# A change to a kernel

A Trainium2 kernel in raw Bass. Each change is traced through the code before it is run; then its result is given, and at the end why.

## The inputs

From the reference program:

~~~python
D_MODEL = 1024
BATCH = 1
SEQ = 1024
DEPTH = 2
GRID_W = 64
CTX_LEN = 256
N_EVEN = (DEPTH + 1) // 2
N_ODD = DEPTH // 2
D_FF = -(-(8 * D_MODEL) // (3 * 256)) * 256
NORM_EPS = 1e-6
D_HY = D_MODEL // 2
HY_ORDER = 2
HY_SHORT = 3
HY_EMB = 33
HY_BANDS = (HY_EMB - 1) // 2
HY_FILTER_ORDER = 64
HY_FAST_DECAY = 0.3
HY_SLOW_DECAY = 1.5
HY_TARGET = 1e-2
MLA_HEADS = 8
MLA_NOPE = 64
MLA_ROPE = 32
MLA_V = 64
MLA_Q_RANK = 384
MLA_KV_RANK = 256
MLA_SCALE = (MLA_NOPE + MLA_ROPE) ** -0.5
ROPE_AXIS = MLA_ROPE // 2
ROPE_BASE = 10000.0
Q_BLOCK = 128
EVEN_IN = (HY_ORDER + 1) * D_HY + MLA_Q_RANK + MLA_KV_RANK + MLA_ROPE
EVEN_MIX = D_HY + MLA_HEADS * MLA_V
D_RNN = 1280
RG_BLOCKS = 10
RG_BW = D_RNN // RG_BLOCKS
RG_CONV = 4
RG_C = 8.0
kernel_name = 'hybrid_hyena_mla_rglru_flow_block'
~~~

The reference program's inputs, by name, type and shape:

~~~text
x: float32 [1, 1024, 1024]
c: float32 [1, 1024]
ctx: float32 [1, 256, 1024]
c_ctx: float32 [1024]
ada_w: float32 [2, 1024, 6144]
ada_b: float32 [2, 6144]
norm1_g: float32 [2, 1024]
norm2_g: float32 [2, 1024]
ffn_w_in: float32 [2, 1024, 5632]
ffn_w_out: float32 [2, 2816, 1024]
ev_w_in: float32 [1, 1024, 2208]
hy_short_w: float32 [1, 3, 1536]
hy_short_b: float32 [1, 1536]
hy_w1: float32 [1, 33, 64]
hy_b1: float32 [1, 64]
hy_w2: float32 [1, 64, 64]
hy_b2: float32 [1, 64]
hy_w3: float32 [1, 64, 1024]
hy_freq: float32 [1, 64]
hy_bias: float32 [1, 2, 512]
mla_q_norm_g: float32 [1, 384]
mla_w_uq: float32 [1, 384, 768]
mla_kv_norm_g: float32 [1, 256]
mla_w_ukv: float32 [1, 256, 1024]
mla_qk_g_q: float32 [1, 96]
mla_qk_g_k: float32 [1, 96]
ev_w_out: float32 [1, 1024, 1024]
rg_w_in: float32 [1, 1024, 2560]
rg_conv_w: float32 [1, 4, 1280]
rg_conv_b: float32 [1, 1280]
rg_w_a: float32 [1, 2, 10, 128, 128]
rg_b_a: float32 [1, 2, 1280]
rg_w_x: float32 [1, 2, 10, 128, 128]
rg_b_x: float32 [1, 2, 1280]
rg_lambda: float32 [1, 2, 1280]
rg_w_out: float32 [1, 1280, 1024]
~~~

## The kernel

This version passes the check below. Parts that the changes do not touch are left out, as marked.

~~~python
import math
from contextlib import ExitStack, contextmanager
import numpy as np
import concourse.bass as bass
from concourse import mybir
F32 = mybir.dt.float32
F32R = mybir.dt.float32r
ACT = mybir.ActivationFunctionType
ALU = mybir.AluOpType
AX_X = mybir.AxisListType.X
P = 128
D = 1024
KT = D // P
LAT, CTX = 1024, 256
T = LAT + CTX
NT = T // P
# ... lines 17 to 21 left out
D_HY = 512
CT = D_HY // P
# ... lines 24 to 30 left out
HID_F = 64
EMB = 33
GRID_W = 64
BANK = 512
CHUNKS = {T: [(0, 512), (512, 512), (1024, 256)], LAT: [(0, 512), (512, 512)]}
N_LAT, R_LAT, M_LAT = 1536, 12, 8
N_CTX, R_CTX, M_CTX = 384, 3, 2
# ... lines 38 to 46 left out
TAB = _n * P
YO_LAT = {1: 0, 2: 256, 3: 512, 4: 768, 5: 1024, 0: 1280, 6: 1408}
YO_CTX = {4: 0, 0: 256}
JOBS = [("lat", 0), ("lat", 1), ("ctx", 0), ("ctx", 1)]
BASE = 16512
C0 = 0
SS0 = 2000
WS = KT * P
W0 = SS0 + T
S0 = W0 + 2 * WS
X0 = S0 + 4 * WS
H0 = X0 + KT * T
R0 = H0 + 2 * KT * T
END = (229368 - BASE) // 32 * 8
ATT0 = END - 4 * T
# ... lines 62 to 68 stand in the diff
    _at += -(-_len // 8) * 8
assert _at <= SS0
class Phase:
    def __init__(self, name, pairs, uses):
        self.name, self.pairs, self.uses = name, pairs, uses
FFN_PAIRS = GROUPS * 3
# ... lines 75 to 78 left out
for _p in PHASES:
    _p.w0, _p.a0, _p.last = _w, _a, _p is PHASES[-1]
    _w += _p.pairs
# ... lines 82 to 84 left out
class Steps:
    def __init__(self, eng, sem):
        self.eng, self.sem, self.n, self.extra = eng, sem, 0, 0
# ... lines 88 to 92 left out
    def settle(self):
        self.eng.wait_ge(self.sem, self.extra + self.n)
    @contextmanager
    def loop(self, count, per):
        before = self.n
# ... lines 98 to 102 left out
class Kernel:
    def __init__(self, nc, ctx, dram):
        self.nc, self.ctx, self.d, self.placed = nc, ctx, dram, {}
        self.bank = ctx.enter_context(nc.psum_tensor("bank", [P, 8, BANK], F32))
        self.acc = [self.bank[:, 3 * s:3 * s + 3, :].rearrange("p b n -> p (b n)") for s in range(2)]
        self.w = [self.at(f"w_raw{s}", W0 + s * WS, [P, WS]) for s in range(2)]
        self.w_hi = [self.at(f"w_hi{s}", S0 + 2 * s * WS, [P, WS], F32R) for s in range(2)]
        self.w_lo = [self.at(f"w_lo{s}", S0 + (2 * s + 1) * WS, [P, WS], F32R) for s in range(2)]
        self.x = self.at("x", X0, [P, KT, T])
        self.h_hi = self.at("h_hi", H0, [P, KT, T], F32R)
        self.h_lo = self.at("h_lo", H0 + KT * T, [P, KT, T], F32R)
        self.ss = self.at("ss", SS0, [P, T])
# ... lines 115 to 121 stand in the diff
        self.w_full = [self.sem(f"weights_landed{s}") for s in range(2)]
        self.split_hi = [self.sem(f"weights_hi{s}") for s in range(2)]
        self.split_lo = [self.sem(f"weights_lo{s}") for s in range(2)]
        self.half_done, self.hi_ready, self.h_mid = self.sem("half_done"), self.sem("hi_ready"), self.sem("h_mid")
        self.acc_full = [self.sem(f"sums_ready{s}") for s in range(2)]
# ... lines 127 to 132 left out
    def at(self, name, word, shape, dt=F32):
        key = (word, tuple(shape), str(dt))
        if key not in self.placed:
            self.placed[key] = self.nc.alloc_sbuf_tensor_at(name, shape, dt, offset=BASE + 4 * word)
        return self.placed[key]
    def sem(self, name):
        return self.ctx.enter_context(self.nc.semaphore(name))
# ... lines 140 to 146 left out
def load_weights(k, e, ph):
    with e.Fori(0, ph.pairs - 1 if ph.last else ph.pairs) as i:
# ... lines 149 to 151 left out
def split_hi(k, e, s, pair, sem, count):
    e.wait_ge(k.w_full[s], pair * 16 + 16)
    e.wait_ge(sem, count)
    e.activation(k.w_hi[s][:, :], k.w[s][:, :], ACT.Copy).then_inc(k.split_hi[s], 1)
def split_lo(k, e, s, pair):
    e.wait_ge(k.split_hi[s], pair + 1)
    e.tensor_tensor(k.w_lo[s][:, :], k.w[s][:, :], k.w_hi[s][:, :].bitcast(F32), ALU.subtract
                    ).then_inc(k.split_lo[s], 1)
def product(k, e, s, out, kt, rhs, tokens, at=0, stride=P, first=True, last=True, ready=None, base=0):
    for kk in range(kt):
        if ready:
            e.wait_ge(ready, base + kk + 1)
        hi, lo = rhs(kk)
# ... lines 165 to 171 left out
def item(k, e, s, pair, use, rhs, tokens, ready=None, base=0):
    e.wait_ge(k.split_lo[s], pair + 1)
# ... lines 174 to 176 left out
class Norm:
# ... lines 178 to 199 left out
    def vector(self, k, e, steps):
        t = self.tiles
        e.wait_ge(k.stat_full, self.n + 1)
        e.tensor_scalar(k.stat[:, 0:t], k.bank[:, 6, 0:t], 1.0 / D, EPS, ALU.mult, ALU.add).then_inc(k.ms_ready, 1)
# ... lines 204 to 209 left out
        def low(kk):
            e.wait_ge(k.hi_ready, self.h_base + kk + 1)
            e.tensor_tensor(k.h_lo[:, kk, 0:self.tokens], self.xr[:, kk % 2, 0:self.tokens],
                            k.h_hi[:, kk, 0:self.tokens].bitcast(F32), ALU.subtract).then_inc(k.h_ready, 1)
# ... lines 214 to 221 left out
    def scalar(self, k, e):
# ... lines 223 to 225 left out
        for c, (c0, m) in enumerate(self.chunks):
            e.wait_ge(k.bc_full, self.bcs + c + 1)
            e.activation(self.rr[:, c0:c0 + m], k.bank[:, 7 - c % 2, 0:m], ACT.Copy).then_inc(k.rr_ready, 1)
# ... lines 229 to 307 left out
def butterfly_lat(e, steps, x, y, t):
    def add(o, a, b, lag=0):
# ... lines 310 to 312 left out
    def fma(o, a, c, b, op=ALU.add, lag=0):
        steps(e.scalar_tensor_tensor(out=o, in0=a, scalar=c, in1=b, op0=ALU.mult, op1=op), lag)
# ... lines 315 to 341 left out
    fma(y[:, 10], t[:, 6], -S3, t[:, 4], lag=2)
    fma(y[:, 3], t[:, 7], -S3, t[:, 5], ALU.subtract, 3)
    fma(y[:, 11], t[:, 7], S3, t[:, 5], ALU.subtract)
def butterfly_ctx(e, steps, x, y):
    steps(e.tensor_tensor(y[:, 0], x[:, 0], x[:, 1], ALU.add))
    steps(e.scalar_tensor_tensor(out=y[:, 2], in0=x[:, 1], scalar=-0.5, in1=x[:, 0], op0=ALU.mult, op1=ALU.add))
# ... lines 348 to 361 left out
def inverse(e, tab, ys, r, pos, ct, out):
    c = TI[r]
    re, im = (ys[:, 2 * pos + n, ct * P:(ct + 1) * P] for n in range(2))
# ... lines 365 to 369 left out
def prologue(k):
    nc, d = k.nc, k.d
    Q = H0
    hw = k.at("hw", Q, [P, NT, D_HY])
    xh = k.at("f_xh", Q + 5120, [P, 12, D_HY])
    spec = k.at("f_spec", Q + 11264, [P, 14, D_HY])
    tab = k.at("f_tab", Q + 18432, [P, TAB])
    win = k.at("window", Q + 20864, [P, NT, D_HY])
    arg = k.at("f_arg", Q + 25984, [P, T])
    tmp = k.at("f_tmp", Q + 27264, [P, T])
    zin = k.at("f_z", Q + 28544, [P, T])
# ... lines 381 to 392 stand in the diff
    C3 = float(np.float32(TWO_PI - C1 - C2))
    MAGIC = 1.5 * 2.0 ** 23
    PI = float(np.nextafter(np.float32(math.pi), np.float32(0)))
    landed, w3_landed, mm_full, arg_ready = k.sem("f_landed"), k.sem("f_w3_landed"), k.sem("f_sums"), k.sem("f_arg")
    sin_ready, steps_sem, tile_full, hw_ready = k.sem("f_sin"), k.sem("f_steps"), k.sem("f_tile"), k.sem("f_hw")
    xh_ready, spec_full, spec_read, stored = k.sem("f_xh"), k.sem("f_spec"), k.sem("f_spec_read"), k.sem("f_stored")
# ... lines 399 to 401 left out
    before = [sum(npos[p] for p, _ in jobs[:j]) for j in range(5)]
    with nc.Block() as block:
        @block.sync
        def _(e):
            e.dma_start(zin[0:EMB, :], d["filter_z"]).then_inc(landed, 16)
            e.dma_start(w12[0:EMB, 0:HID_F], d["hy_w1"]).then_inc(landed, 16)
            e.dma_start(w12[0:HID_F, HID_F:2 * HID_F], d["hy_w2"]).then_inc(landed, 16)
            e.dma_start(k.mlp[0:HID_F, :], d["mlp"]).then_inc(landed, 16)
            e.dma_start(k.cc[:, :], d["cc"]).then_inc(vectors_landed, 16)
# ... lines 411 to 416 stand in the diff
            e.dma_start(tab[:, :], d["tab_f"]).then_inc(tab_landed, 16)
# ... lines 418 to 423 stand in the diff
        def _(e):
            for s in range(2):
                e.sem_inc(k.acc_free[s], 1)
                e.sem_inc(k.acc_full[s], 1)
            e.wait_ge(landed, 64)
            for c, n in CHUNKS[T]:
                mm = e.matmul(k.acc[0][0:HID_F, c:c + n], w12[0:EMB, 0:HID_F], zin[0:EMB, c:c + n], start=True, stop=True)
# ... lines 431 to 434 left out
            for c, n in CHUNKS[T]:
                mm = e.matmul(k.acc[0][0:HID_F, c:c + n], w12[0:HID_F, HID_F:2 * HID_F], tmp[0:HID_F, c:c + n],
# ... lines 437 to 440 left out
            for order in range(2):
                for t in range(NT):
                    g = order * NT + t
                    if g >= 2:
                        e.wait_ge(hw_ready, g - 1)
                    e.matmul(k.bank[:, 6 + g % 2, :], tmp[0:HID_F, t * P:(t + 1) * P],
                             w3[0:HID_F, order * D_HY:(order + 1) * D_HY], start=True, stop=True).then_inc(tile_full, 1)
                ada.products(k, e, 4)
                if order == 0:
                    e.wait_ge(tab_landed, 16)
                for j in (2 * order, 2 * order + 1):
                    part = jobs[j][0]
                    e.wait_ge(xh_ready, j + 1)
                    residues, spread = (ORDER_LAT, SPREAD_LAT) if part == "lat" else (ORDER_CTX, SPREAD_CTX)
                    for pos, r in enumerate(residues):
                        g = before[j] + pos
# ... lines 457 to 459 left out
                        forward(e, k, tab, xh, r, spread[r], k.bank[:, b, :], k.bank[:, b + 1, :]).then_inc(spec_full, 1)
                        if part == "lat" and pos in (2, 4):
# ... lines 462 to 464 left out
        def _(e):
# ... lines 466 to 474 left out
            def reduce_angle(sums, n):
                rows = slice(0, HID_F)
                e.wait_ge(mm_full, n + 1)
                steps(e.tensor_scalar(arg[rows, :], sums[rows, 0:T], k.mlp[rows, n:n + 1], k.mlp[rows, 2:3], ALU.add, ALU.mult))
                steps(e.tensor_scalar(tmp[rows, :], arg[rows, :], 1.0 / TWO_PI, MAGIC, ALU.mult, ALU.add))
                steps(e.tensor_scalar(tmp[rows, :], tmp[rows, :], MAGIC, None, ALU.subtract))
# ... lines 481 to 485 left out
            reduce_angle(k.acc[0], 1)
            e.wait_ge(win_landed, 16)
            for order in range(2):
                for t in range(NT):
                    g = order * NT + t
# ... lines 491 to 496 stand in the diff
                if j:
                    e.wait_ge(spec_full, before[j])
                    e.wait_ge(stored, 16 * j)
                butterfly_lat(e, steps, hw[:, 0:M_LAT], xh, spec[:, 0:10])
                e.sem_inc(xh_ready, 1)
                e.wait_ge(spec_full, before[j + 1])
                butterfly_ctx(e, steps, hw[:, M_LAT:NT], xh)
                e.sem_inc(xh_ready, 1)
# ... lines 505 to 507 left out
        def _(e):
            e.wait_ge(vectors_landed, 48)
            e.wait_ge(padded, 1)
            e.activation(k.silu_c[:, :].rearrange("p (k w) -> p k w", w=32)[:, :, 0:2],
                         k.cc[:, :].rearrange("p (k w) -> p k w", w=2), ACT.Silu).then_inc(silu_ready, 1)
# ... lines 513 to 517 left out
            for n in range(2):
                e.wait_ge(arg_ready, n + 1)
                e.activation(tmp[0:HID_F, :], arg[0:HID_F, :], ACT.Sin).then_inc(sin_ready, 1)
# ... lines 521 to 525 left out
            for j, (part, order) in enumerate(jobs):
                if part == "lat":
# ... lines 528 to 530 left out
                for pos in range(npos[part]):
                    g = before[j] + pos
                    e.wait_ge(spec_full, g + 1)
                    b = 2 * (g % 2)
                    e.activation(spec[:, 2 * pos:2 * pos + 2, :], k.bank[:, b:b + 2, :], ACT.Copy).then_inc(spec_read, 1)
# ... lines 536 to 538 left out
                e.dma_start(d["spec_" + part][order], spec[:, 0:2 * npos[part], :]).then_inc(stored, 16)
# ... lines 540 to 542 left out
        def _(e):
            e.memset(k.silu_c[:, :], 0.0).then_inc(padded, 1)
            for s in range(2):
                e.sem_inc(ada.stored[s], 1)
            e.memset(k.ss[:, :], 0.0).then_inc(cleared, 1)
            e.wait_ge(cleared, 1)
            for kk in range(KT):
                e.wait_ge(k.sq_ready, kk + 1)
                e.tensor_tensor(k.ss[:, :], k.ss[:, :], sq[:, kk % 2, :], ALU.add).then_inc(k.ss_done, 1)
                e.wait_ge(k.ss_done, kk + 1)
    k.sqs += KT
def even_in(k):
# ... lines 555 to 559 left out
    centre, done, steps_sem, stored = k.sem("tap1"), k.sem("conv3_done"), k.sem("conv3_steps"), k.sem("u_stored")
    uc_free = k.sem("uc_free")
    w0, a0 = ph.w0, ph.a0
    HP = 6
    taps = k.hy_w[:, :].rearrange("p (m t) -> p m t", t=3)
    with nc.Block() as block:
        @block.sync
        def _(e):
            load_weights(k, e, ph)
        @block.tensor
        def _(e):
            norm.tensor(k, e)
            with e.Fori(0, ph.pairs) as i:
                for s in range(2):
                    item(k, e, s, i + w0, i + a0, k.rhs_h, T, ready=k.h_ready, base=norm.h_base)
        @block.scalar
        def _(e):
            norm.scalar(k, e)
            split_hi(k, e, 0, w0, k.acc_full[0], 1)
            with e.Fori(0, HP) as i:
                for s in range(2):
                    split_hi(k, e, 1 - s, i + (w0 + s), k.acc_full[1 - s], i + (a0 + 1 + s))
                    e.wait_ge(k.acc_full[s], full(i + a0))
                    e.wait_ge(uc_free, i * 2 + (s + 1))
                    e.activation(uc[:, s, :], k.acc[s][:, 0:T], ACT.Identity, scale=taps[:, i * 2 + s, 1:2],
                                 bias=k.hy_b[:, bass.ds(i * 2 + s, 1)]).then_inc(centre, 1)
            for j in range(LT + 1):
                s, pair = j % 2, HP + j // 2
                if j < LT:
                    split_hi(k, e, 1 - s, w0 + pair + s, k.acc_full[1 - s], a0 + pair + 1 + s)
                e.wait_ge(k.acc_full[s], full(a0 + pair))
                if j < LT:
                    e.activation(lat[:, j, :], k.acc[s][:, 0:T], ACT.Copy).then_inc(k.acc_free[s], 1)
                else:
                    e.activation(rope[0:ROPE, :], k.acc[s][0:ROPE, 0:T], ACT.Copy).then_inc(k.acc_free[s], 1)
        @block.vector
        def _(e):
# ... lines 597 to 599 left out
            with steps.loop(HP, 6) as i:
                for s in range(2):
                    split_lo(k, e, 1 - s, i + (w0 + s))
                    e.wait_ge(centre, i * 2 + (s + 1))
# ... lines 604 to 615 left out
                    e.sem_inc(done, 1)
# ... lines 617 to 619 left out
        def _(e):
            e.sem_inc(uc_free, 2)
            with e.Fori(0, HP) as i:
                for s in range(2):
                    e.wait_ge(done, i * 2 + (s + 1))
                    e.dma_start(d["u"][i * 2 + s], uc[:, s, :]).then_inc(stored, 16)
                    e.wait_ge(stored, i * 32 + (16 * s + 16))
                    e.sem_inc(uc_free, 1)
# ... lines 628 to 634 left out
def latents(k):
# ... lines 636 to 649 left out
    at = R0 + 8000
# ... lines 651 to 673 left out
    with nc.Block() as block:
        @block.sync
        def _(e):
            for t, name in ((wq, "w_uq"), (wkv, "w_ukv"), (cos, "cos"), (sin, "sin")):
                e.dma_start(t[:, :, :], d[name]).then_inc(landed, 16)
            e.dma_start(gq[:, :], d["gq"]).then_inc(landed, 16)
            e.dma_start(gk[:, :], d["gk"]).then_inc(landed, 16)
            e.wait_ge(landed, 96)
        @block.gpsimd
        def _(e):
            with e.Fori(0, NT // 2) as i:
                for s in range(2):
                    e.wait_ge(freed[s], i * 2 + 2)
                    e.tensor_copy(lcur[:, s, :, :], lat[:, :, bass.ds(i * 256 + s * P, P)]).then_inc(cur[s], 1)
                    e.tensor_copy(rcur[0:ROPE, s, :], rope[0:ROPE, bass.ds(i * 256 + s * P, P)]).then_inc(cur[s], 1)
# ... lines 689 to 719 left out
        def _(e):
            with e.Fori(0, NT // 2) as i:
# ... lines 722 to 724 left out
                for s in range(2):
# ... lines 726 to 730 left out
                    e.activation(sqr[:, :], k.bank[:, 4 * s + 1, 384:384 + ROPE], ACT.Square).then_inc(hsq, 1)
# ... lines 732 to 741 left out
        def _(e):
            for s in range(2):
                e.sem_inc(freed[s], 2)
            steps = Steps(e, steps_sem)
            e.wait_ge(landed, 96)
            for kk in range(3):
                e.tensor_scalar(wq[:, kk, :], wq[:, kk, :], k.g_lat[:, kk:kk + 1], None, ALU.mult).then_inc(folded, 1)
            for kk in range(2):
                e.tensor_scalar(wkv[:, kk, :], wkv[:, kk, :], k.g_lat[:, 3 + kk:4 + kk], None, ALU.mult).then_inc(folded, 1)
            with steps.loop(NT // 2, 48) as i:
                for s in range(2):
# ... lines 753 to 755 left out
                    e.tensor_scalar(st[:, 1:2], k.bank[:, 4 * s, 386:387], 1.0 / KV_RANK, EPS, ALU.mult, ALU.add).then_inc(ms, 1)
# ... lines 757 to 780 left out
                    for x, out, tmp1, tmp2, n in ((q[:, :, NOPE:QD], q[:, :, NOPE:QD], t1[:, :, :], t2[:, :, :], HEADS),
# ... lines 782 to 785 left out
                        for a in range(2):
                            pick = lambda y, b: y.rearrange("p h (g c) -> p h g c", g=2)[:, :, :, 8 * b:8 * b + 8]
# ... lines 788 to 791 left out
                    e.tensor_copy(kk_[:, :, NOPE:QD], kout[:, :, :].to_broadcast([P, HEADS, ROPE])).then_inc(tok, 1)
# ... lines 793 to 797 left out
def attention(k):
# ... lines 799 to 838 left out
    with nc.Block() as block:
        @block.gpsimd
        def _(e):
            for h in range(2):
                e.tensor_copy(qcur[0:QD, h, :], qT[0:QD, h, :]).then_inc(q_ready, 1)
            with e.Fori(0, TURNS - 1) as i:
                for hp in range(2):
                    e.wait_ge(s_full, i * N + (hp * NT + NT))
                    e.tensor_copy(qcur[0:QD, hp, :], qT[0:QD, i * 2 + (hp + 2), :]).then_inc(q_ready, 1)
        @block.tensor
        def _(e):
            e.sem_inc(pv_out, 2)
            e.sem_inc(t_read, 2)
# ... lines 852 to 895 left out
        def _(e):
# ... lines 897 to 914 left out
            e.sem_inc(inverse_ready, 2)
# ... lines 916 to 919 left out
        def _(e):
# ... lines 921 to 926 left out
            def body(t, ends):
                for n in range(N):
# ... lines 929 to 932 left out
                    for g, (g0, m) in enumerate(groups(keys)):
                        e.wait_ge(t_full, t.group(n) + (g + 1))
                        e.activation(pT[:, n % 2, g0:g0 + m, :].rearrange("p a b -> p (a b)"),
                                     k.bank[:, 6 + (G[n] + g) % 2, 0:m * P], ACT.Copy).then_inc(t_read, 1)
            exps(Turn(0), 0)
            turns(e, body)
            for t in range(NT):
                e.wait_ge(aT_full, t + 1)
                e.activation(attT[:, :, t * P:(t + 1) * P], k.bank[:, t % 8, :].rearrange("p (f c) -> p f c", c=P),
                             ACT.Copy).then_inc(aT_read, 1)
def hyena(k):
    nc, d = k.nc, k.d
    at, CH = X0, D_HY // 2
    xh = [k.at(f"h_xh{h}", at + h * 14 * CH, [P, 14, CH]) for h in range(2)]
    yr = [k.at(f"h_yr{h}", at + h * 14 * CH, [P, 2, 1536]) for h in range(2)]
    ys = [k.at(f"h_ys{h}", at + 7168 + h * 14 * CH, [P, 14, CH]) for h in range(2)]
    spec = k.at("h_spec", at + 14336, [P, 14, D_HY])
    gate = k.at("h_gate", at + 21504, [P, CT, T])
    zt = [k.at(f"h_zt{h}", at + 26624 + h * M_LAT * CH, [P, M_LAT, CH]) for h in range(2)]
    cv = [k.at(f"h_cv{h}", at + 26624 + h * M_LAT * CH, [P, 2, LAT]) for h in range(2)]
    z = k.at("h_z", R0, [P, CT, T])
# ... lines 954 to 965 stand in the diff
    yo = {"lat": YO_LAT, "ctx": YO_CTX}
    jobs = [(part, order, h) for part, order in JOBS for h in range(2)]
    pairs = [[(j, *jobs[j]) for j in (2 * u, 2 * u + 1)] for u in range(len(JOBS))]
    zb = [sum(blocks[p] for p, _, _ in jobs[:j]) for j in range(9)]
    pb = [sum(len(resid[p]) for p, _, _ in jobs[:j]) for j in range(9)]
    tok0 = {"lat": 0, "ctx": LAT}
    width = {"lat": 1536, "ctx": 384}
    spare = k.at("h_spare", S0 + TAB + 4 * CH, [P, 2, 2, P])
    assert TAB + 4 * CH + 4 * P <= 4 * WS
    sums = lambda h: k.bank[:, 4 * h:4 * h + 3, :].rearrange("p b n -> p (b n)")
    with nc.Block() as block:
        @block.sync
        def _(e):
            e.dma_start(z[:, :, :], d["u"][0:CT].rearrange("m p t -> p m t")).then_inc(landed, 16)
            e.dma_start(tf[:, :], d["tab_f"]).then_inc(landed, 16)
            e.dma_start(ti[:, :], d["tab_i"]).then_inc(landed, 16)
            for j, (part, order) in enumerate(JOBS):
                if j:
                    e.wait_ge(sp_read, pb[2 * j])
                e.dma_start(spec[:, 0:2 * len(resid[part]), :], d["spec_" + part][order]).then_inc(spec_in, 16)
                if j:
                    e.wait_ge(z_ready, 2 * j)
                e.dma_start(gate[:, :, :], d["u"][CT * (1 + order):CT * (2 + order)].rearrange("m p t -> p m t")
                            ).then_inc(gate_in, 16)
            e.wait_ge(gate_in, 64)
        @block.tensor
        def _(e):
            e.wait_ge(landed, 48)
            for pair in pairs:
                for j, part, order, h in pair:
                    if j >= 2:
                        e.wait_ge(z_ready, j - 1)
                        e.wait_ge(yr_read, 2 * (j - h))
                    for m in range(blocks[part]):
                        for c in range(2):
                            tok = tok0[part] + m * P
                            tr = e.transpose(k.bank[:, 4 * h + m // 2, m % 2 * CH + c * P:m % 2 * CH + (c + 1) * P],
# ... lines 1003 to 1005 left out
                for j, part, order, h in pair:
                    e.wait_ge(xh_ready, j + 1)
                    for pos, r in enumerate(resid[part]):
                        b = 4 * h + pos % 4
                        if pos >= 4:
                            e.wait_ge(sp_read, pb[j] + pos - 3)
# ... lines 1012 to 1018 stand in the diff
                        out = sums(h)
                        for pos, r in enumerate(resid[part]):
                            o = yo[part][r]
                            mm = inverse(e, ti, ys[h], r, pos, c, out[:, o:o + (P if r in (0, 6) else 2 * P)])
                        mm.then_inc(yr_full, 1)
        @block.scalar
        def _(e):
            for pair in pairs:
                for j, part, order, h in pair:
                    for m in range(0, blocks[part], 2):
                        e.wait_ge(zt_full, (zb[j] + m) // 2 + 1)
                        e.activation(zt[h][:, m:m + 2, :].rearrange("p m c -> p (m c)"), k.bank[:, 4 * h + m // 2, :],
                                     ACT.Copy).then_inc(zt_read, 1)
                for j, part, order, h in pair:
                    for c in range(2):
                        e.wait_ge(yr_full, 2 * j + c + 1)
                        e.activation(yr[h][:, c, 0:width[part]], sums(h)[:, 0:width[part]], ACT.Copy).then_inc(yr_read, 1)
        @block.vector
        def _(e):
            steps = Steps(e, steps_sem)
            def tt(o, a, b, op, lag=0):
                steps(e.tensor_tensor(o, a, b, op), lag)
            def fma(o, a, c, b, op=ALU.add, lag=0):
# ... lines 1042 to 1059 stand in the diff
                y = lambda r, im=0, n=P: yr[:, :, YO_LAT[r] + im * P:YO_LAT[r] + im * P + n]
                buf = lambda n, w=P: i_tmp[:, n * 256:n * 256 + 2 * w].rearrange("p (c t) -> p c t", c=2)
                ps, qw = buf(0, 2 * P), buf(2, 2 * P)
                u, v = [buf(4 + n) for n in range(3)], [buf(7 + n) for n in range(3)]
                ev, od, od2 = [buf(10), buf(11)], [buf(12), buf(13)], [spare[:, n] for n in range(2)]
                out = lambda m: cv[:, :, m * P:(m + 1) * P]
                tt(ps, y(1, n=2 * P), y(5, n=2 * P), ALU.add, 1)
                tt(qw, y(1, n=2 * P), y(5, n=2 * P), ALU.subtract, 2)
                p_, s_, q_, w_ = ps[:, :, 0:P], ps[:, :, P:], qw[:, :, 0:P], qw[:, :, P:]
                tt(u[0], y(0), y(4), ALU.add, 3)
                fma(ev[0], y(4), -0.5, y(0), lag=2)
                fma(ev[1], y(2), -0.5, y(6), lag=1)
                fma(u[1], y(4, 1), -S3, ev[0], lag=2)
                fma(u[2], y(4, 1), S3, ev[0], lag=2)
                fma(v[1], y(2, 1), S3, ev[1], lag=3)
                fma(v[2], y(2, 1), -S3, ev[1], lag=4)
                tt(v[0], y(6), y(2), ALU.add)
                def even(m, lag):
                    tt(ev[m % 2], u[m % 3], v[m % 3], ALU.subtract if m % 2 else ALU.add, lag)
                def emit(ms):
                    for m in ms:
                        tt(out(m + 2), ev[m % 2], od[m % 2], ALU.subtract, 1)
                    for m in ms:
                        if m >= 4:
                            tt(out(m - 4), ev[m % 2], od[m % 2], ALU.add, 1)
                    steps.settle()
                even(0, 1)
                even(3, 1)
                tt(od[0], p_, y(3), ALU.add, 1)
                tt(od[1], y(3, 1), s_, ALU.subtract, 1)
                emit((0, 3))
                even(1, 1)
                fma(od2[0], s_, -0.5, y(3, 1), ALU.subtract, 1)
                fma(od2[1], p_, -0.5, y(3), lag=1)
                fma(od[1], q_, S3, od2[0], lag=1)
                fma(od[0], w_, -S3, od2[1], lag=1)
# ... lines 1096 to 1098 left out
                fma(od2[1], p_, 0.5, y(3), ALU.subtract, 1)
                fma(od[1], q_, -S3, od2[0], lag=1)
                even(2, 1)
                fma(od[0], w_, -S3, od2[1])
                emit((5, 2))
            def back_ctx(yr, cv, i_tmp):
                re, im, r0 = yr[:, :, 0:P], yr[:, :, P:2 * P], yr[:, :, 2 * P:3 * P]
                tmp = i_tmp[:, 0:256].rearrange("p (c t) -> p c t", c=2)
                fma(tmp, re, -0.5, r0)
                fma(cv[:, :, 0:P], im, -S3, tmp)
                fma(cv[:, :, P:2 * P], im, S3, tmp)
            for pair in pairs:
                for j, part, order, h in pair:
                    e.wait_ge(zt_read, zb[j + 1] // 2)
                    if part == "lat":
# ... lines 1114 to 1116 left out
                    e.sem_inc(xh_ready, 1)
                e.wait_ge(spec_in, 16 * (j // 2 + 1))
                for j, part, order, h in pair:
                    products(j, part, h)
                for j, part, order, h in pair:
# ... lines 1122 to 1135 stand in the diff
def add_branch(k, e, s, m, gate, old, tokens):
    for n, (a, b) in enumerate(((0, LAT), (LAT, T))[:1 + (tokens > LAT)]):
        ins = e.scalar_tensor_tensor(out=k.x[:, m, a:b], in0=k.acc[s][:, a:b], scalar=gate(m, n),
                                     in1=old[:, m, a:b], op0=ALU.mult, op1=ALU.add)
    ins.then_inc(k.acc_free[s], 1)
# ... lines 1141 to 1153 left out
def even_out(k):
# ... lines 1155 to 1157 left out
    x_in, cleared, z_hi, z_ready = k.sem("ev_x_in"), k.sem("ev_cleared"), k.sem("ev_z_hi"), k.sem("ev_z_ready")
    z = k.at("h_z", R0, [P, CT, T])
    attT = k.at("attT", ATT0, [P, 4, T])
    sq = k.at("sq_ev", R0 + CT * T, [P, 2, T])
    source = lambda kk: z[:, kk, :] if kk < CT else attT[:, kk - CT, :]
    rows = gate_rows(k, 0, 2)
    with nc.Block() as block:
        @block.sync
        def _(e):
            e.dma_start(k.x[:, :, :], d["x"]).then_inc(x_in, 16)
            load_weights(k, e, ph)
            e.wait_ge(x_in, 16)
        @block.tensor
        def _(e):
            with e.Fori(0, ph.pairs) as i:
                for s in range(2):
                    item(k, e, s, i + w0, i + a0, k.rhs_h, T, ready=z_ready, base=0)
        @block.scalar
        def _(e):
            split_hi(k, e, 0, w0, k.acc_full[0], a0 + 1)
            for kk in range(KT):
                e.activation(k.h_hi[:, kk, :], source(kk), ACT.Copy).then_inc(z_hi, 1)
            with e.Fori(0, ph.pairs) as i:
                for s in range(2):
                    split_hi(k, e, 1 - s, i + (w0 + s), k.acc_full[1 - s], i + (a0 + 1 + s))
                    square_tile(k, e, s, i * 2 + s, i + a0, base, sq, T)
        @block.vector
        def _(e):
            split_lo(k, e, 0, w0)
            for kk in range(KT):
                e.wait_ge(z_hi, kk + 1)
                e.tensor_tensor(k.h_lo[:, kk, :], source(kk), k.h_hi[:, kk, :].bitcast(F32), ALU.subtract
                                ).then_inc(z_ready, 1)
            e.wait_ge(x_in, 16)
            with e.Fori(0, ph.pairs) as i:
                for s in range(2):
                    split_lo(k, e, 1 - s, i + (w0 + s))
                    e.wait_ge(k.acc_full[s], full(i + a0))
                    add_branch(k, e, s, i * 2 + s, lambda m, n: rows[:, m, n:n + 1], k.x, T)
        @block.gpsimd
        def _(e):
            sum_squares(k, e, cleared, base, sq, T)
    k.sqs += KT
def ffn(k, layer):
# ... lines 1202 to 1228 left out
    with nc.Block() as block:
        @block.sync
        def _(e):
            load_weights(k, e, ph)
        @block.tensor
        def _(e):
            norm.tensor(k, e)
            def take_in(g, buf, at):
                for t in range(HG):
                    for s in range(2):
                        item(k, e, s, at[0] + t, at[1] + t, k.rhs_h, tokens, ready=k.h_ready, base=norm.h_base)
            def take_out(g, buf, at, ends):
                e.wait_ge(lo_done, g * HG + (HG + 1))
                rhs = lambda kk: (hid_hi[buf][:, kk, :], hid_lo[buf][:, kk, :])
                for m in range(KT):
                    s = m % 2
                    if m % half == 0:
                        e.wait_ge(k.split_lo[m // half], at[0] + 1)
                    e.wait_ge(k.acc_free[s], at[1] + (m // 2 + 1))
                    product(k, e, m // half, k.acc[s], HG, rhs, tokens, at=m % half * P, stride=half * P
                            ).then_inc(k.acc_full[s], 1)
            schedule(e, take_in, take_out)
# ... lines 1251 to 1277 left out
        def _(e):
            norm.vector(k, e, Steps(e, steps_sem))
            e.sem_inc(lo_done, 1)
            def take_in(g, buf, at):
                for t in range(HG):
# ... lines 1283 to 1290 left out
                    e.sem_inc(k.acc_free[1], 1)
                    e.wait_ge(hi_done, g * HG + (t + 1))
                    e.tensor_tensor(hid_lo[buf][:, t, 0:tokens], hid[:, 0:tokens],
                                    hid_hi[buf][:, t, 0:tokens].bitcast(F32), ALU.subtract).then_inc(lo_done, 1)
# ... lines 1295 to 1306 left out
            def _(e):
                e.wait_ge(k.stat_full, norm.n + 1)
                sum_squares(k, e, cleared, base, sq, tokens)
    if not last:
        k.sqs += KT
def rg_lru(k):
# ... lines 1313 to 1321 left out
    centre, conv, gw_in, steps_sem = k.sem("r_centre"), k.sem("r_conv"), k.sem("r_gw"), k.sem("r_steps")
# ... lines 1323 to 1329 left out
    with nc.Block() as block:
        @block.sync
        def _(e):
            e.dma_start(d["x_kept"], k.x[:, :, 0:LAT]).then_inc(kept, 16)
            e.dma_start(gw[:, :, :], d["rg_gw"][0]).then_inc(gw_in, 16)
            with e.Fori(0, RT - 1) as i:
                load_next(k, e, i + w0)
                e.wait_ge(k.acc_full[1], full(i * 3 + (a0 + 2)))
                e.dma_start(gw[:, :, :], d["rg_gw"][i + 1]).then_inc(gw_in, 16)
            load_next(k, e, w0 + RT - 1)
            e.wait_ge(kept, 16)
        @block.tensor
        def _(e):
            norm.tensor(k, e)
            with e.Fori(0, RT) as i:
                item(k, e, 0, i + w0, i * 3 + a0, k.rhs_h, T, ready=k.h_ready, base=norm.h_base)
                item(k, e, 1, i + w0, i * 3 + a0, k.rhs_h, LAT)
                e.wait_ge(gw_in, i * 16 + 16)
                e.wait_ge(conv, i + 1)
                for g in range(4):
                    s = g % 2
                    e.wait_ge(k.acc_free[s], i * 3 + (a0 + 2 + g // 2))
                    for c, n in CHUNKS[T]:
                        mm = e.matmul(k.acc[s][:, c:c + n], gw[:, g, :], xc[:, c:c + n], start=True, stop=True)
                    mm.then_inc(k.acc_full[s], 1)
        @block.scalar
        def _(e):
            norm.scalar(k, e)
            e.wait_ge(kept, 16)
            e.sem_inc(y_done, 1)
            e.sem_inc(mixed, 1)
            def branches(i):
                e.wait_ge(k.acc_full[0], full(i * 3 + a0))
                e.activation(xc[:, :], k.acc[0][:, 0:T], ACT.Identity, scale=taps[:, i, 2:3],
                             bias=k.rg_b[:, bass.ds(i, 1)]).then_inc(centre, 1)
# ... lines 1365 to 1367 left out
            def gates(i, more):
# ... lines 1369 to 1376 left out
                e.sem_inc(sig, 1)
# ... lines 1378 to 1398 left out
        def _(e):
            steps = Steps(e, steps_sem)
            norm.vector(k, e, steps)
            def convolution(i):
                e.wait_ge(centre, i + 1)
                n = 0
                for tap, sh in ((0, -2), (1, -1), (3, 1)):
                    for lo0, hi0 in ((0, LAT), (LAT, T)):
                        lo, hi = lo0 + max(0, -sh), hi0 - max(0, sh)
# ... lines 1408 to 1417 left out
                e.sem_inc(conv, 1)
            def block_of(i, more):
# ... lines 1420 to 1422 left out
                e.sem_inc(gated, 1)
# ... lines 1424 to 1432 left out
                e.sem_inc(mixed, 1)
# ... lines 1434 to 1442 left out
                e.sem_inc(y_done, 1)
# ... lines 1444 to 1463 left out
        def _(e):
            e.dma_start(x_old[:, :, :], d["x_kept"]).then_inc(x_in, 16)
            load_weights(k, e, ph)
            e.wait_ge(x_in, 16)
        @block.tensor
        def _(e):
            with e.Fori(0, KT // 2) as i:
                for s in range(2):
                    for h in range(2):
                        e.wait_ge(k.split_lo[h], i * 2 + (w0 + s + 1))
                        if h == 0:
                            e.wait_ge(k.acc_free[s], i + (a0 + 1))
                        rhs = lambda kk: (y_hi[:, h * half + kk, :], y_lo[:, h * half + kk, :])
                        product(k, e, h, k.acc[s], half, rhs, LAT, first=(h == 0), last=(h == 1), ready=y_ready,
                                base=h * half).then_inc(k.acc_full[s] if h else k.half_done, 1)
        @block.scalar
        def _(e):
            for kk in range(RT):
                e.activation(y_hi[:, kk, :], y[:, kk, :], ACT.Copy).then_inc(y_hi_done, 1)
            with e.Fori(0, KT // 2) as i:
                for s in range(2):
                    split_hi(k, e, 1, i * 2 + (w0 + s), k.acc_full[1 - s], i + (a0 + 1 + s))
                    split_hi(k, e, 0, i * 2 + (w0 + s + 1), k.half_done, i * 2 + (s + 1))
                    square_tile(k, e, s, i * 2 + s, i + a0, base, sq, LAT)
        @block.vector
        def _(e):
            for kk in range(RT):
                e.wait_ge(y_hi_done, kk + 1)
                e.tensor_tensor(y_lo[:, kk, :], y[:, kk, :], y_hi[:, kk, :].bitcast(F32), ALU.subtract
                                ).then_inc(y_ready, 1)
            e.wait_ge(x_in, 16)
            e.wait_ge(y_ready, RT)
            with e.Fori(0, KT // 2) as i:
                for s in range(2):
                    split_lo(k, e, 1, i * 2 + (w0 + s))
                    split_lo(k, e, 0, i * 2 + (w0 + s + 1))
                    e.wait_ge(k.acc_full[s], full(i + a0))
                    add_branch(k, e, s, i * 2 + s, lambda m, n: rows[:, m, n:n + 1], x_old, LAT)
        @block.gpsimd
        def _(e):
            sum_squares(k, e, cleared, base, sq, LAT)
# ... lines 1505 to 1521 left out
def _tables():
    t0, q = np.arange(P)[:, None], np.arange(P)[None, :]
# ... lines 1524 to 1534 left out
    return tuple(np.concatenate(x, axis=1).astype(np.float32) for x in (fwd, inv))
# ... lines 1536 to 1547 left out
    return (np.ascontiguousarray(np.concatenate(zs, axis=1), dtype=np.float32),
            np.ascontiguousarray(np.concatenate(wins, axis=1), dtype=np.float32))
def _rope_tables():
# ... lines 1551 to 1554 left out
    for g, pos in enumerate((row, col)):
        ang = pos[:, None] * inv[None, :]
# ... lines 1557 to 1559 left out
    lay = lambda a: np.ascontiguousarray(a.reshape(NT, P, ROPE).transpose(1, 0, 2))
    return lay(cos), lay(sin)
def _tiles(w, m=P):
    kk, mm = w.shape
    return np.ascontiguousarray(w.reshape(kk // P, P, mm // m, m).transpose(2, 1, 0, 3))
def _ffn(a, l):
    fi = a["ffn_w_in"][l].reshape(KT, P, 2, GROUPS, HG, P).transpose(3, 4, 2, 1, 0, 5).reshape(GROUPS, HG, 2, P, WS)
    fo = a["ffn_w_out"][l].reshape(GROUPS, HG, P, 2, D // 2).transpose(0, 3, 2, 1, 4).reshape(GROUPS, 1, 2, P, WS)
# ... lines 1568 to 1571 left out
def _columns(v):
    v = np.asarray(v)
    return np.ascontiguousarray(v.reshape(-1, P).T)
def layout(inp):
# ... lines 1576 to 1578 left out
    o["x"] = np.ascontiguousarray(x.T.reshape(KT, P, T).transpose(1, 0, 2))
    o["cc"] = np.ascontiguousarray(np.stack([a["c"][0], a["c_ctx"]], -1).reshape(KT, P, 2).transpose(1, 0, 2).reshape(P, 16))
    aw = a["ada_w"].reshape(2, KT, P, ADA_LOADS // 2, ADA_M, P)
    o["ada_w"] = np.ascontiguousarray(aw.transpose(0, 3, 2, 1, 4, 5)).reshape(ADA_LOADS, P, KT, ADA_M * P)
    o["ada_b"] = _columns(a["ada_b"])
    o["gains"] = _columns(np.stack([a["norm1_g"][0], a["norm2_g"][0], a["norm1_g"][1], a["norm2_g"][1]]))
    ev = np.zeros((D, 18 * P), np.float32)
    ev[:, :a["ev_w_in"].shape[2]] = a["ev_w_in"][0]
    ri = a["rg_w_in"][0].reshape(KT, P, 2, RT, P)
    ri = ri[:, :, ::-1].transpose(3, 2, 1, 0, 4).reshape(RT, 2, P, WS)
    ro = a["rg_w_out"][0].reshape(2, RT // 2, P, KT, P)
    ro = ro.transpose(3, 0, 2, 1, 4).reshape(KT, 2, P, RT // 2 * P)
    ro = np.concatenate([ro, np.zeros((KT, 2, P, WS - RT // 2 * P), np.float32)], axis=-1)
    o["weights"] = np.ascontiguousarray(np.concatenate([
        _tiles(ev).reshape(9, 2, P, WS), _tiles(a["ev_w_out"][0]).reshape(4, 2, P, WS), _ffn(a, 0), ri, ro, _ffn(a, 1)]))
# ... lines 1594 to 1600 stand in the diff
    o["w_uq"] = np.ascontiguousarray(a["mla_w_uq"][0].reshape(3, P, -1).transpose(1, 0, 2))
    o["w_ukv"] = np.ascontiguousarray(a["mla_w_ukv"][0].reshape(2, P, -1).transpose(1, 0, 2))
    o["gq"] = np.ascontiguousarray(np.broadcast_to(a["mla_qk_g_q"][0], (P, QD)))
    o["gk"] = np.ascontiguousarray(np.broadcast_to(a["mla_qk_g_k"][0], (P, QD)))
    o["rg_w"] = np.ascontiguousarray(a["rg_conv_w"][0].T.reshape(RT, P, 4).transpose(1, 0, 2).reshape(P, 40))
    o["rg_b"] = _columns(a["rg_conv_b"][0])
    gw = np.stack([a["rg_w_a"][0], a["rg_w_x"][0]], axis=1)
    o["rg_gw"] = np.ascontiguousarray(gw.transpose(2, 3, 0, 1, 4)).reshape(RT, P, 4, P)
    gb = np.stack([a["rg_b_a"][0], a["rg_b_x"][0]], axis=1).reshape(2, 2, RT, P)
    o["rg_ba"] = np.ascontiguousarray(gb.transpose(3, 2, 0, 1)).reshape(P, 40)
    o["rg_lam"] = np.ascontiguousarray(a["rg_lambda"][0].reshape(2, RT, P).transpose(2, 1, 0)).reshape(P, 20)
# ... lines 1612 to 1615 left out
    o["pick"] = np.ascontiguousarray(np.tile(np.eye(32, 2, dtype=np.float32), (4, 1)))
    o["ones"] = np.ones((P, P), np.float32)
    return o
def build(nc, arrays):
# ... lines 1620 to 1623 left out
    dram["spec_lat"] = nc.dram_tensor("spec_lat", (2, P, 14, D_HY), F32, kind="Internal").ap()
    dram["spec_ctx"] = nc.dram_tensor("spec_ctx", (2, P, 4, D_HY), F32, kind="Internal").ap()
    dram["out"] = nc.dram_tensor("out_0", (P, KT, LAT), F32, kind="ExternalOutput").ap()
    program(nc, dram)
def kernel(**inputs):
# ... lines 1629 to 1635 left out
    return np.ascontiguousarray(out.transpose(1, 0, 2).reshape(D, LAT).T)[None]
~~~

## The check

Each version is built for the chip and then run in the instruction-level simulator with its race detector on. The run must end, and the outputs must be finite and agree with the reference within bounds. A version can fail by a data race, a semaphore race, a deadlock, NaN or inf, wrong values, a read of memory that it has not written, or a refusal by the build. The simulator fills memory that was never written with NaN and refuses most reads of bytes that still belong to an earlier tile.

## Change 1, to the kernel above

~~~diff
--- before.py
+++ after.py
@@ -62,7 +62,7 @@
 CONSTS = {}
 _at = C0
 for _name, _len in (("ident", P), ("ones", P), ("mods", 2 * 96), ("coef", 4 * 32), ("gains", 4 * KT), ("ada_b", 2 * 48),
-                    ("hy_w", 12 * 3), ("hy_b", 12), ("hy_bias", 8), ("mlp", 3), ("cc", 16), ("silu_c", KT * 32), ("pick", 2),
+                    ("hy_w", 12 * 3), ("hy_b", 12), ("mlp", 3), ("cc", 16), ("silu_c", KT * 32), ("pick", 2),
                     ("g_lat", 5), ("rg_w", 40), ("rg_b", 10), ("rg_ba", 40), ("rg_lam", 20), ("rg_sp", 80),
                     ("stat", 16), ("rstd", 16)):
     CONSTS[_name] = (_at, _len)
@@ -115,7 +115,7 @@
         self.c = c = {name: self.at("c_" + name, at, [P, n]) for name, (at, n) in CONSTS.items()}
         self.ident, self.ones, self.mods, self.coef = c["ident"], c["ones"], c["mods"], c["coef"]
         self.gains, self.ada_b, self.cc, self.silu_c = c["gains"], c["ada_b"], c["cc"], c["silu_c"]
-        self.hy_w, self.hy_b, self.hy_bias, self.mlp = c["hy_w"], c["hy_b"], c["hy_bias"], c["mlp"]
+        self.hy_w, self.hy_b, self.mlp = c["hy_w"], c["hy_b"], c["mlp"]
         self.g_lat, self.stat, self.rstd = c["g_lat"], c["stat"], c["rstd"]
         self.rg_w, self.rg_b, self.rg_ba = c["rg_w"], c["rg_b"], c["rg_ba"]
         self.rg_lam, self.rg_sp = c["rg_lam"], c["rg_sp"]
@@ -381,12 +381,14 @@
     w3 = k.at("f_w3", S0 + KT * ADA_M * P, [P, 2 * D_HY])
     sq = k.at("sq_first", Q + 5120, [P, 2, T])
     ada = Stream(k)
-    names = ["gains", "ada_b", "hy_w", "hy_b", "hy_bias", "g_lat", "rg_w", "rg_b", "rg_ba", "ones"]
+    names = ["gains", "ada_b", "hy_w", "hy_b", "g_lat", "rg_w", "rg_b", "rg_ba", "ones"]
     lam, sp = k.rg_lam, k.rg_sp
     x_landed, vectors_landed, others, win_landed, tab_landed = (k.sem(n) for n in (
         "x_landed", "vectors_landed", "constants_landed", "window_landed", "table_landed"))
     decay_steps, acts, cleared = k.sem("decay_steps"), k.sem("setup_acts"), k.sem("x_cleared")
     w12 = k.at("f_w12", Q + 29824, [P, 2 * HID_F])
+    bias_row = k.at("f_bias_row", W0, [P, 2 * D_HY])
+    bias_landed = k.sem("filter_bias_landed")
     TWO_PI = 2.0 * math.pi
     C1 = 6.28125
     C2 = float(np.float32(TWO_PI - C1))
@@ -411,6 +413,7 @@
             e.dma_start(lam[:, :], d["rg_lam"]).then_inc(vectors_landed, 16)
             e.dma_start(k.c["pick"][:, :], d["pick"]).then_inc(vectors_landed, 16)
             e.dma_start(w3[0:HID_F, :], d["hy_w3"]).then_inc(w3_landed, 16)
+            e.dma_start(bias_row[0:1, :], d["hy_bias"]).then_inc(bias_landed, 16)
             e.dma_start(k.ident[:, :], d["ident"]).then_inc(ident_landed, 16)
             e.dma_start(win[:, :, :], d["window"]).then_inc(win_landed, 16)
             e.dma_start(k.x[:, :, :], d["x"]).then_inc(x_landed, 16)
@@ -418,6 +421,7 @@
             for name in names:
                 e.dma_start(k.c[name][:, :], d[name]).then_inc(others, 16)
             ada.load(k, e)
+            e.wait_ge(xh_ready, 3)
             load_pair(k, e, 0)
             e.wait_ge(others, 16 * len(names))
         @block.tensor
@@ -491,6 +495,11 @@
                     e.wait_ge(tile_full, g + 1)
                     e.tensor_tensor(hw[:, t, :], k.bank[:, 6 + g % 2, :], win[:, t, :], ALU.mult).then_inc(hw_ready, 1)
                 e.wait_ge(hw_ready, (order + 1) * NT)
+                e.wait_ge(bias_landed, 16)
+                for centre, n in ((M_LAT // 2, N_LAT), (M_LAT + M_CTX // 2, N_CTX)):
+                    steps(e.scalar_tensor_tensor(out=hw[0:1, centre, :], in0=bias_row[0:1, order * D_HY:(order + 1) * D_HY],
+                                                 scalar=1.0 / n, in1=hw[0:1, centre, :], op0=ALU.mult, op1=ALU.add), 1)
+                steps.settle()
                 j = 2 * order
                 if not j:
                     e.wait_ge(k.ss_done, KT)
@@ -954,12 +963,13 @@
     ti = k.at("h_ti", R0 + 5120, [P, TAB])
     assert R0 + 5120 + TAB <= ATT0 and at + 30720 == R0
     tf = k.at("h_tf", S0, [P, TAB])
-    t = [k.at(f"h_t{n}", S0 + TAB + n * CH, [P, CH]) for n in range(4)]
+    terms = [k.at("h_terms0", S0 + TAB, [P, 2, 2, CH]), k.at("h_terms1", SS0, [P, 2, 2, CH])]
     g_tmp = [k.at(f"h_bt{h}", at + 7168 + h * 14 * CH, [P, 10, CH]) for h in range(2)]
     i_tmp = [k.at(f"h_it{h}", at + 7168 + h * 14 * CH, [P, 14 * CH]) for h in range(2)]
     landed, spec_in, gate_in = k.sem("y_landed"), k.sem("y_spec_in"), k.sem("y_gate_in")
     zt_full, zt_read, xh_ready, sp_full, sp_read = (k.sem("y_" + n) for n in ("ztf", "ztr", "xh", "spf", "spr"))
     yr_full, yr_read, z_ready, steps_sem = (k.sem("y_" + n) for n in ("yrf", "yrr", "z", "steps"))
+    ys_done, conv_ready = k.sem("y_ys"), k.sem("y_conv")
     blocks = {"lat": M_LAT, "ctx": M_CTX}
     resid = {"lat": ORDER_LAT, "ctx": ORDER_CTX}
     spread = {"lat": SPREAD_LAT, "ctx": SPREAD_CTX}
@@ -1012,7 +1022,7 @@
                         forward(e, k, tf, xh[h], r, spread[part][r], k.bank[:, b, 0:CH], k.bank[:, b, CH:]
                                 ).then_inc(sp_full, 1)
                 for j, part, order, h in pair:
-                    e.wait_ge(sp_read, pb[j + 1])
+                    e.wait_ge(ys_done, pb[j + 1])
                     for c in range(2):
                         if c:
                             e.wait_ge(yr_read, 2 * j + 1)
@@ -1042,18 +1052,19 @@
                 steps(e.scalar_tensor_tensor(out=o, in0=a, scalar=c, in1=b, op0=ALU.mult, op1=op), lag)
             def products(j, part, h):
                 for pos in range(len(resid[part])):
-                    e.wait_ge(sp_full, pb[j] + pos + 1)
+                    g = pb[j] + pos
+                    e.wait_ge(sp_full, g + 1)
                     b = 4 * h + pos % 4
-                    zr, zi = k.bank[:, b, 0:CH], k.bank[:, b, CH:]
+                    z2 = k.bank[:, b, :].rearrange("p (n c) -> p n c", n=2)
                     hr, hi = (spec[:, 2 * pos + n, h * CH:(h + 1) * CH] for n in range(2))
-                    tt(t[0][:, :], zr, hr, ALU.mult, 1)
-                    tt(t[1][:, :], zi, hi, ALU.mult, 1)
-                    if pos:
-                        e.wait_ge(sp_read, pb[j] + pos)
-                    tt(t[2][:, :], zr, hi, ALU.mult, 1)
-                    tt(t[3][:, :], zi, hr, ALU.mult, 2)
-                    tt(ys[h][:, 2 * pos, :], t[0][:, :], t[1][:, :], ALU.subtract, 1)
-                    e.tensor_tensor(ys[h][:, 2 * pos + 1, :], t[2][:, :], t[3][:, :], ALU.add).then_inc(sp_read, 1)
+                    t = terms[g % 2]
+                    if g >= 2:
+                        e.wait_ge(ys_done, g - 1)
+                    real = t.rearrange("p a n c -> p (a n) c")[:, 0:4:3, :]
+                    steps(e.tensor_tensor(real, z2, hr.unsqueeze(1).to_broadcast([P, 2, CH]), ALU.mult), 1)
+                    steps(e.scalar_tensor_tensor(out=t[:, 1, 0, :], in0=z2[:, 1, :], scalar=-1.0, in1=hi, op0=ALU.mult,
+                                                 op1=ALU.mult), 1)
+                    e.tensor_tensor(t[:, 0, 1, :], z2[:, 0, :], hi, ALU.mult).then_inc(sp_read, 1)
                     steps.settle()
                 e.wait_ge(sp_read, pb[j] + pos + 1)
             def back_lat(yr, cv, i_tmp):
@@ -1122,14 +1133,23 @@
                     t0, n = tok0[part], blocks[part] * P
                     e.wait_ge(yr_read, 2 * (j + 1))
                     (back_lat if part == "lat" else back_ctx)(yr[h], cv[h], i_tmp[h])
-                    for c in range(2):
-                        ct = 2 * h + c
-                        fma(cv[h][:, c, 0:n], z[:, ct, t0:t0 + n],
-                            k.hy_bias[:, order * CT + ct:order * CT + ct + 1], cv[h][:, c, 0:n])
+                    steps.settle()
+                    e.sem_inc(conv_ready, 1)
+        @block.gpsimd
+        def _(e):
+            for pair in pairs:
+                for j, part, order, h in pair:
+                    for pos in range(len(resid[part])):
+                        g = pb[j] + pos
+                        e.wait_ge(sp_read, g + 1)
+                        t = terms[g % 2]
+                        e.tensor_tensor(ys[h][:, 2 * pos:2 * pos + 2, :], t[:, 0], t[:, 1], ALU.add).then_inc(ys_done, 1)
+                for j, part, order, h in pair:
+                    t0, n = tok0[part], blocks[part] * P
+                    e.wait_ge(conv_ready, j + 1)
                     e.wait_ge(gate_in, 16 * (j // 2 + 1))
                     e.tensor_tensor(z[:, 2 * h:2 * h + 2, t0:t0 + n], cv[h][:, :, 0:n],
                                     gate[:, 2 * h:2 * h + 2, t0:t0 + n], ALU.mult).then_inc(z_ready, 1)
-                    e.wait_ge(z_ready, j + 1)
 def gate_rows(k, layer, part):
     gates = k.mods[:, 96 * layer:96 * layer + 96].rearrange("p (m w) -> p m w", w=2)
     return gates[:, 8 * part:8 * part + 8, :]
@@ -1594,7 +1614,7 @@
     assert len(o["weights"]) == ALL_PAIRS
     o["hy_w"] = np.ascontiguousarray(a["hy_short_w"][0].T.reshape(12, P, 3).transpose(1, 0, 2).reshape(P, 36))
     o["hy_b"] = _columns(a["hy_short_b"][0])
-    o["hy_bias"] = _columns(a["hy_bias"][0])
+    o["hy_bias"] = np.ascontiguousarray(a["hy_bias"][0].reshape(1, 2 * D_HY))
     o["mlp"] = np.ascontiguousarray(np.stack([a["hy_b1"][0], a["hy_b2"][0], a["hy_freq"][0]], -1))
     o["hy_w1"], o["hy_w2"], o["hy_w3"] = a["hy_w1"][0], a["hy_w2"][0], a["hy_w3"][0]
     o["g_lat"] = _columns(np.concatenate([a["mla_q_norm_g"][0], a["mla_kv_norm_g"][0]]))
~~~

### Trace

1. The hunks in order.
 - `CONSTS` and `Kernel`: the 8-word `hy_bias` slot goes and later constants move down.
 - Prologue setup: `names` loses one entry; `bias_row` appears at `W0`, `[P, 1024]`, with semaphore `filter_bias_landed`.
 - Prologue sync: a DMA into `bias_row[0:1, :]`, and `e.wait_ge(xh_ready, 3)` before `load_pair(k, e, 0)`.
 - Prologue vector: two `scalar_tensor_tensor` on `hw[0:1, centre, :]`, centre 4 and 9, then `settle`.
 - Hyena setup: `terms` at `S0 + TAB` and `SS0`, plus `ys_done` and `conv_ready`.
 - Hyena tensor: the inverse waits on `ys_done`.
 - `products`: three vector instructions into `terms[g % 2]`.
 - Hyena tail: the bias `fma` goes; a gpsimd block adds the terms and multiplies by the gate.
 - Layout: `hy_bias` becomes `(1, 1024)`.

2. Constants. The slots only shrink, so `assert _at <= SS0` still holds. The name `hy_bias` leaves `names`, so the loop no longer asks for `k.c["hy_bias"]`, and `16 * len(names)` follows the list. The hyena use of `k.hy_bias` goes too. Whether an unprinted line waits for a literal 160 on `others` cannot be seen.

3. `bias_row`. `W0` with `[P, 1024]` in F32 is the key of `w_raw0` (WS = 1024), so `at` returns that same tensor. Partition 0 is written from a `(1, 1024)` DRAM array, and vector reads it after `bias_landed` 16. Does another prologue buffer sit there? The printed ones start at `H0` or `S0`, with `sq` at `Q + 5120`. The `Stream` buffers are left out. The old code issues `load_pair` into the weight buffers straight after `ada.load` with no printed wait, which suggests that the stream is elsewhere but does not prove it.

4. Does the weight load overwrite the row before order 1 reads it? Vector settles the order-1 STTs and then runs `butterfly_lat` for j = 2. `xh_ready` takes 1, 2 after order 0 and 3 after that third butterfly. Sync's wait for 3 covers both reads.
 Can that wait hang? Third-butterfly needs include `spec_full`, `stored`, `tile_full` and `win_landed`; the DMAs among them are issued earlier on sync or on scalar, and all of `names` and `ada.load` precede the wait. No printed prologue line needs `w_full`. It closes.

5. The two STTs. `hw_ready` is waited to (order+1)·10 first, so tiles 4 and 9 are written. Both inputs and the output start at partition 0, so the Trainium skill's VectorE warning about two SBUF inputs in different quadrants does not apply. Tiles 4 and 9 are disjoint; `settle` precedes the butterfly that reads them.

6. Is a delta at those positions, scaled 1/n, equal to the removed `bias * z`? For lat, `out(m - 4)` maps convolution tile m to output tile m−4, so output is shifted by 4 tiles = 512. A delta at tile 4, partition 0 is lag 0. For m = 0, `out(m + 2)` takes tile 6, again shift 4. For ctx, N is 3 tiles and `cv[:, :, 0:P]` takes `im` with −S3, which is tile 1; centre is `M_LAT + 1` = 9. Both agree.
 The scale: forward and inverse tables are shared by the 1536 and 384 transforms, and the printed ACT copies carry no scale. A factor depending on N must then enter by the per-tile `win`. The bias skips `win`, so 1/1536 and 1/384 are the matching kind of factor. A further factor of 2 in the unprinted tables cannot be excluded, but nothing printed suggests it. Lat and ctx, order 0 and 1, use rows `order * D_HY`, which `reshape(1, 2 * D_HY)` gives.

7. `products` arithmetic. `(a n)` indices 0 and 3 are t[0,0] and t[1,1]. They get zr·hr and zi·hr. The STT puts −zi·hi in t[1,0]; the last puts zr·hi in t[0,1]. The gpsimd sum of `t[:, 0]` and `t[:, 1]` gives zr·hr − zi·hi and zr·hi + zi·hr: correct. Each vector instruction has one PSUM input, the other is SBUF. The slice `0:4:3` counts two elements, matching `[P, 2, CH]`.

8. `sp_read` now rides on the third instruction while the STT may be outstanding under lag 1. Can gpsimd or a PE overwrite overtake the STT? The Trainium skill says the VectorE queue is strict FIFO, and an increment fires on instruction completion. `add_branch` likewise attaches `acc_free` only to the second of two STTs while PE overwrites both column ranges; there the first read is not separately waited. That supports this use. Within vector there is no read of a term just written. `settle` follows.

9. Reuse of `terms`. g = 0, 1 need no wait. g = 2 waits `ys_done` 1, when gpsimd has finished g = 0. For lat, seven residues: g = 7 (h = 1, first) waits 6, so g = 5 is read and slot 1 is free. The last lat g = 13 waits 12. The next pair continues with the global g, and gpsimd has finished all earlier ones. Both sides use `pb[j] + pos`, so the slots match.

10. Space. `terms[0]` is 4·256 = 1024 words from `S0 + TAB`; `spare` begins at `+4 * CH`, just after. `terms[1]` spans SS0..SS0+1024, inside `ss` (1280 words) and below W0. `ss` is consumed by the norm of `even_in`, and `even_out` clears it by its own `cleared`; hyena's printed code never reads it.

11. `ys` written by gpsimd. PE's inverse waits `ys_done` pb[j+1]: 7 for j = 0, 14 for j = 1. Each `ys_done` implies the `sp_read` of its g, so the inverse writing banks 4h..4h+2 still follows vector's PSUM reads. `i_tmp[h]` shares `ys[h]`; vector touches it after `yr_read` 2(j+1), which follows `yr_full` after the matmuls. `g_tmp` of the next pair comes after the same chain. In the other direction, gpsimd's write follows `sp_read`, which follows the butterfly in vector's order. It closes.

12. Gate multiplication. Vector settles `cv[h]` and increments `conv_ready`; gpsimd waits j+1. `cv` shares `zt`: the next pair's scalar write needs `zt_full`, hence PE past `z_ready` j−1. For j = 2 that is 1 and for j = 3 it is 2, exactly the gate reads of h = 0 and h = 1. Vector's removed `z_ready` wait is replaced by its `zt_read` wait along that chain. Sync reloads `gate` after `z_ready` 2j, so gpsimd has finished with it. All operands are SBUF, and each elementwise lane stays on its own core's partitions.

13. Could the three engines wait in a ring? Gpsimd serves every product of both h before the gates; vector issues both h's products before either back transform. PE runs both forwards before either inverse. Pair 1 starts when gpsimd signals the pair-0 gates, which need only `conv_ready` and `gate_in`. The last pair, j = 6 and 7, ends with z_ready 8, and no wait asks for more. Spec reload at `sp_read` pb[2j] is met by the products alone. No ring exists.

14. Weighing. No certain fault was found. The riskiest access is gpsimd's read of t[1,0] after `sp_read`, closed by VectorE's FIFO completion with `.then_inc(sp_read, 1)` on the last writer. Next come the 1/n scale and the unseen `Stream` placement beside `bias_row`; both fit the printed lines. The forecast is a pass.

Verdict before the run: it passes the check (chance of passing: 82 in 100).

### Result

The version passed the check. It also gave the right result on a Trainium2 chip.

## Why change 1 passed

A near version failed with a data race:

~~~text
RaceCondition: Single-core race (core 0)
WRITE(ada_w1_90) without proper synchronization with prior op WRITE(f_bias_row_94) that updates filter_bias_landed to 16, but this WRITE only waited on filter_bias_landed >= 0. Both are SDMA packets (numbered per (queue, engine) ring, over the whole run, in the order their producers registered them): prior is packets on HWDGE queue of SP (qSPDynamicHW) engines 0 (#8 on engine 0); current is packets on HWDGE queue of SP (qSPDynamicHW) engines 0,1,2,3,4,5,6,7,8,9,10,11,12,13,14,15 (#23 on engine 0): same ring (engine 0), but no packet from #8 up to (not including) #23 carries DMB or WB, and a bi [cut]
[cut]
~~~

From that version to this one:

~~~diff
--- before.py
+++ after.py
@@ -388,5 +388,5 @@
     decay_steps, acts, cleared = k.sem("decay_steps"), k.sem("setup_acts"), k.sem("x_cleared")
     w12 = k.at("f_w12", Q + 29824, [P, 2 * HID_F])
-    bias_row = k.at("f_bias_row", Q + 29824 + 2 * HID_F, [P, 2 * D_HY])
+    bias_row = k.at("f_bias_row", W0, [P, 2 * D_HY])
     bias_landed = k.sem("filter_bias_landed")
     TWO_PI = 2.0 * math.pi
@@ -422,4 +422,5 @@
                 e.dma_start(k.c[name][:, :], d[name]).then_inc(others, 16)
             ada.load(k, e)
+            e.wait_ge(xh_ready, 3)
             load_pair(k, e, 0)
             e.wait_ge(others, 16 * len(names))
~~~

The easiest place to break was the memory under `bias_row`. Its DMA is issued on sync before `ada.load(k, e)` and `load_pair(k, e, 0)`, and vector reads the row again for order 1.

The near version put the row at `Q + 29824 + 2 * HID_F`, which is H0 + 29952. Its message names WRITE(ada_w1) against WRITE(f_bias_row), where the later write waited only for `filter_bias_landed >= 0`. Both are SP-queue DMAs, and the message says the shared ring carried no barrier between them. The Trainium skill's DMA page states the rule: being on the same queue does not make an earlier DMA's write finish before a later one's, and the order a kernel author can rely on is the completion semaphore. The stream's buffer therefore overlapped the row; its placement is in left-out lines.

This version uses `W0`, words 3280 to 4303, which is `w_raw0`. It is off the stream buffers, as the clean run confirms. The next writer there is likely `load_pair`, whose body is left out. The added `e.wait_ge(xh_ready, 3)` stands in front of it, so it is issued only after the third increment. The third increment follows vector's `e.wait_ge(bias_landed, 16)`, the order-1 bias steps, `steps.settle()` and the third butterfly, so both the row's landing and its last read are covered. `W0` without that wait is not run.

The trace in hindsight. The forecast was right. Steps 3 and 4 decided it: they placed the row on `w_raw0` and showed that `xh_ready` 3 follows both reads. Step 3 has one false statement: "The printed ones start at H0 or S0". The prologue also uses `k.x` at X0, `k.ss` at SS0 and constants from C0; `ss` covers words 2000 to 3279 and ends just before W0, so the conclusion stands. Step 3 guessed the stream's place from old issue order, and step 6 inferred the 1/n scale without the tables; the result supports both. Step 2's doubt about a literal 160 is settled too, since nine names reach only 144. Step 9 mislabels one index: g = 13 is the last product of the first pair, not the last lat one. `JOBS` has two lat orders with two halves each, so the lat products run to g = 27. The rule `ys_done` >= g - 1 holds there too. The other recounted semaphore values and term slots agree.

To carry over. When a new DMA target borrows existing memory, find each other writer of those bytes, even on the same queue, and check that its issue waits for a semaphore that follows the borrowed data's landing and last read.
